# A change to a kernel

A Trainium2 kernel in raw Bass. Each change is traced through the code before it is run; then its result is given, and at the end why.

## The inputs

From the reference program:

~~~python
D_MODEL = 1024
BATCH = 1
SEQ = 512
DEPTH = 2
N_META = 16
NORM_EPS = 1e-6
SSM_D_INNER = 2 * D_MODEL
SSM_HEAD_DIM = 64
SSM_HEADS = SSM_D_INNER // SSM_HEAD_DIM
SSM_GROUPS = 4
SSM_HEADS_PER_GROUP = SSM_HEADS // SSM_GROUPS
SSM_STATE = 128
SSM_CONV = 4
SSM_CHUNK = 256
SSM_CONV_DIM = SSM_D_INNER + 2 * SSM_GROUPS * SSM_STATE
SSM_IN_DIM = SSM_D_INNER + SSM_CONV_DIM + SSM_HEADS
SB_HEAD_DIM = 64
SB_HEADS = D_MODEL // SB_HEAD_DIM
SB_WIDTH = SB_HEADS * SB_HEAD_DIM
SB_Q_BLOCK = 128
D_FF = 256 * ((8 * D_MODEL // 3 + 255) // 256)
FFN_CONV = 3
HEAD_DIM = 64
FOX_HEADS = 8
RET_HEADS = 8
FOX_WIDTH = FOX_HEADS * HEAD_DIM
RET_WIDTH = RET_HEADS * HEAD_DIM
EVEN_MIX_WIDTH = FOX_WIDTH + RET_WIDTH
FOX_Q_BLOCK = 128
RET_CHUNK = 128
EVEN_SIZES = (FOX_WIDTH, FOX_WIDTH, FOX_WIDTH, FOX_HEADS, RET_WIDTH, RET_WIDTH, RET_WIDTH, EVEN_MIX_WIDTH)
EVEN_IN = sum(EVEN_SIZES)
EVEN_SPLITS = tuple(int(v) for v in np.cumsum(EVEN_SIZES)[:-1])
NSA_HEADS = 16
def setup_inputs(seed=0):
    out = dict(first_inputs(seed))
    for name, value in second_inputs(seed + 1).items():
        if name != "x":
            out[name + "_2"] = value
    return out
def setup_inputs(seed=0):
    import zlib
    import numpy as np
    out = dict(_drawn_inputs(seed))
    spreads = {}
    factors = {'kv_norm': 4.857,
     'sb_norm': 8.0,
     'ffn_norm': 2.926,
     'ffn_conv_b': 2.876,
     'even_b_f_2': 42.352,
     'even_gn_g_2': 2.894,
     'odd_norm_g_2': 3.478,
     'odd_b_gate_2': 7.019,
     'odd_pe_k_2': 8.0,
     'odd_pe_v_2': 3.523}
    for name, (base, spread) in spreads.items():
        noise = np.random.default_rng([zlib.crc32(name.encode()), seed]).standard_normal(out[name].shape)
        drawn = base * np.exp(spread * noise) if base else spread * noise
        out[name] = jnp.asarray(drawn.astype(out[name].dtype))
    for name, factor in factors.items():
        out[name] = (out[name] * factor).astype(out[name].dtype)
    return out
~~~

## The kernel

This version passes the check below. Parts that the changes do not touch are left out, as marked.

~~~python
from contextlib import ExitStack
import numpy as np
import concourse.bass as bass
from concourse import mybir
F32 = mybir.dt.float32
ACT = mybir.ActivationFunctionType
ALU = mybir.AluOpType
AX = mybir.AxisListType
P = 128
D = 1024
KD = D // P
META = 16
S = 512
L = META + S
LH = L // 2
BANK = 512
EPS = 1e-6
GN_EPS = 1e-5
BIG = 1e30
# ... lines 20 to 22 left out
DI = 2048
# ... lines 24 to 28 left out
DH = 64
FOXH = 8
RETH = 8
NH = 16
# ... lines 33 to 35 left out
R = 4
# ... lines 37 to 40 left out
WEIGHT_GAIN = {"sbk": "kv_norm", "sbv": "kv_norm", "sbq": "sb_norm"}
def layout(fields):
    at, out = 0, {}
# ... lines 44 to 61 left out
def ssd_order():
# ... lines 63 to 78 left out
    order = [("dt", 0, 0), ("stat", 0, 0)] + projections(0) + [("dtt", 0, 0), ("z", 0, 0), ("end", 0, 0)]
# ... lines 80 to 84 left out
        last = g == GROUPS - 1
# ... lines 86 to 122 left out
TILES = [("ssd", len(SSD_M)), ("ffn0a", 22), ("down0a", 8), ("ffn0b", 22), ("down0b", 8),
# ... lines 124 to 128 left out
         ("od_vs", 4), ("od_vw", 4), ("od_z", 8), ("ck", 2), ("ck2", 1), ("cv", 2), ("cv2", 1), ("oout", 8)]
SPLIT_RUNS = [("ssd", "od_z"), ("oout", "oout")]
SBU = 3 * SBH // 2
SBW = 1360
TOP = 17.0
# ... lines 134 to 142 stand in the diff
        out[name] = at
        at += n
    return out, at
U0, N_UNITS = bases(STREAM)
M0, N_TILES = bases(TILES)
# ... lines 148 to 151 left out
for _stage, _units in STREAM:
    for _i, (_a, _b) in enumerate(SPLIT_RUNS):
# ... lines 154 to 163 left out
def build(nc, x_in, stream, down, params_in, tables_in, out):
    ctx = ExitStack()
    with ctx:
        def sb(name, shape):
            return ctx.enter_context(nc.sbuf_tensor(name, shape, F32))
# ... lines 169 to 176 left out
        def sem(name):
            if name not in sems:
                sems[name] = ctx.enter_context(nc.semaphore(name))
            return sems[name]
# ... lines 181 to 184 left out
        sq = sb("sq", [P, 2, L])
        sd = sb("sd", [P, L])
# ... lines 187 to 191 left out
        arena, arena_at = sb_at("arena", [P, ARENA])
        ident_b = ctx.enter_context(nc.sbuf_tensor("ident_b", [P, P], mybir.dt.bfloat16))
        hidden_b = ctx.enter_context(nc.sbuf_tensor("hidden_b", [P, P], mybir.dt.bfloat16))
        PS = [ctx.enter_context(nc.psum_tensor(f"PS{i}", [P, 2 * BANK], F32)) for i in range(2)]
        PC = ctx.enter_context(nc.psum_tensor("PC", [P, 2, BANK], F32))
        PD = ctx.enter_context(nc.psum_tensor("PD", [P, 2, BANK], F32))
        def prm(name, rows=P):
            at, n = PARAMS[name]
            return par[0:rows, at:at + n]
# ... lines 201 to 221 left out
        def r32(ap, first=None):
            for at, cols, t in rounded[ap.tensor.name]:
                if at == first or first is None and at <= ap.offset < at + cols:
                    return bass.AP(tensor=t, offset=ap.offset - at if at else ap.offset,
                                   ap=((cols, P),) + tuple(ap.ap)[1:])
        def split(ap, first=None):
            return r32(ap, first).bitcast(F32)
# ... lines 229 to 232 left out
        yh, yl = (arena[:, n * KD * S:(n + 1) * KD * S].rearrange("p (k l) -> p k l", k=KD) for n in range(2))
# ... lines 234 to 250 left out
        ident, ones = prm("ident"), prm("ones")
# ... lines 252 to 255 left out
        w_ready = [sem(f"w_ready{r}") for r in range(R)]
# ... lines 257 to 284 left out
        def signal(eng, *what):
            eng.drain()
            for s in what:
                eng.sem_inc(s, 1)
        def slot_of(stage, r):
            return (N0[stage] + r) % R
        def tile_wait(eng, stage, it, per, j):
            eng.wait_ge(ps_full, it * per + M0[stage] + j + 1)
# ... lines 293 to 296 left out
        def acquire(eng, stage, it, per, j):
            assert per % 2 == 0 or isinstance(it, int) and it == 0
            eng.wait_ge(free_of(stage, j), it * (per // 2) + (M0[stage] + j) // 2 + 1)
# ... lines 300 to 330 left out
        ev = carve([("q", 8, S), ("k", 8, S), ("vf", 4, S), ("vr", 4, S), ("z", 8, S), ("negc", S), ("NB", 2, S),
                    ("decay", 2, S), ("go", S), ("gd", S), ("mean", P), ("nm", 4, 4), ("rs", 4, 4), ("X", 4, 2, S),
                    ("PT", 2, 2, S)])
        def mix_pair(n):
            return n // 6, n % 6 < 3, n % 3
        def mix_parts(n):
            _, ret, part = mix_pair(n)
            tiles = ([(0, 0)], [(1, 0), (3, 384)], [(2, 0)]) if ret else ([(3, 0)], [(2, 0), (0, 384)], [(1, 0)])
            return [(a, at, S - P * a if ret else P * (a + 1)) for a, at in tiles[part]]
        def mix_s(n, e):
            return PS[n % 2][:, e * BANK:(e + 1) * BANK]
        def part_of(n):
            return 3 * (n // 6) + max(n % 6 - 3, 0), 3 * (n // 6) + min(n % 6, 3)
# ... lines 344 to 362 stand in the diff
        uv = uT[:, :, 0:S]
        ffn = carve([("act", DK, L), ("acth", DK, L), ("rawg", FCONV - 1 + L), ("rawv", FCONV - 1 + L), ("cg", L), ("cvv", L)])
        NORM = {n: i for i, n in enumerate(["ffn0", "sb", "ffn1", "even", "odd", "last"])}
        H_BASE = {n: 8 * i for n, i in NORM.items()}
        U_BASE = {n: 8 * i for n, i in NORM.items()}
        HI_BASE = {"ffn0": 0, "sb": 8, "ffn1": 16, "even": 24, "odd": 32}
        SQ_BASE = {"ffn0": 0, "sb": 8, "ffn1": 16, "even": 24, "odd": 40, "last": 48}
# ... lines 370 to 376 left out
        def _(sp):
            def load_stage(stage, n, first_unit=0):
# ... lines 379 to 382 left out
                def load(it, r, first):
                    if in_run:
                        h = H0[stage] + r
                        slot, ready = raw_slot(h), raw_ready[h % HS]
                        if run_start and first and r < HS:
                            sp.wait_ge(ps_full, M0[stage])
                        elif not first or h >= HS:
                            done, value = rest_done(h - 2)
                            sp.wait_ge(done, value if first else it * R + value)
                    else:
# ... lines 393 to 400 left out
                        elif stage == "cv":
                            sp.wait_ge(ps_full, M0["ck"])
                        elif before in RUN_OF:
                            sp.wait_ge(ps_full, M0[stage])
                        elif n_ >= R:
                            sp.wait_ge(ps_full, used_up(U0[stage] + r - R))
# ... lines 407 to 432 left out
            for stage, n in STREAM:
# ... lines 434 to 443 left out
                if stage == "od_vw":
                    sp.wait_ge(sem("pad2"), 1)
                    for which, (raw, moved) in enumerate((("kc", 1), ("vc", 1), ("ks", 0), ("kw", 0))):
                        sp.wait_ge(sem("odk_full"), 2 * which + 2)
                        for gg in range(NG):
                            src = odr[raw][DH * (gg % 2):DH * (gg % 2) + DH, gg // 2, :]
                            dst = od["A2"][:, which, gg, :] if moved else od["ksd" if raw == "ks" else "kwd"][:, gg, :]
                            sp.dma_start(dst[0:DH, 0:S], src).then_inc(sem("dup"), 16)
                            sp.dma_start(dst[DH:P, 0:S - moved], src[:, moved:S]).then_inc(sem("dup"), 16)
# ... lines 453 to 462 left out
        def _(pe):
# ... lines 464 to 502 left out
            def unit_ready(stage, it, r):
                if stage in RUN_OF:
                    done, value = rest_done(H0[stage] + r)
                    pe.wait_ge(done, it * R + value)
                else:
                    pe.wait_ge(w_ready[slot_of(stage, r)], 16 * it + 16 * ((N0[stage] + r) // R + 1))
# ... lines 509 to 675 left out
            neg_tri, neg_ones = prm("neg_tri"), prm("neg_ones")
            def sb_scores(u):
# ... lines 678 to 680 left out
                def part(e, a, key, n, q0, q1, start):
# ... lines 682 to 712 left out
            def sb_sums(u):
                def add(e, a, w, rhs):
# ... lines 715 to 772 left out
            def mix_scores(n):
                t, ret, part = mix_pair(n)
# ... lines 775 to 807 left out
            def fox_outputs(n):
                t, _, part = mix_pair(n)
# ... lines 810 to 823 left out
            def ret_outputs(n):
                t, _, part = mix_pair(n)
# ... lines 826 to 842 left out
            def group_mean(t, which):
# ... lines 844 to 846 left out
                mm(PD[:, 1, :], ev["mean"], ev["go"], start=True, stop=True).then_inc(sem("gm_full"), 1)
# ... lines 848 to 869 left out
            project_units("eout", 4, yl, yh, (sem("y_full"), [2 * k + 1 if k < 4 else 2 * k - 8 for k in range(KD)]))
# ... lines 871 to 884 left out
            for which, stage in enumerate(("ck", "cv")):
# ... lines 886 to 902 left out
                else:
                    for g in range(NG):
                        for hid in range(2):
                            last = mm(t[:, g * DH:(g + 1) * DH], od["h1v"][:, hid, g, :, :].rearrange("p a b -> p (a b)"),
                                      prm("wv2").rearrange("p (a m) -> p a m", a=2)[:, hid, :], start=hid == 0, stop=hid == 1)
                last.then_inc(ps_full, 1)
            pe.wait_ge(sem("od_full"), 5)
            def odd_scores(n):
# ... lines 911 to 917 stand in the diff
                                rows = slice(DH * e, DH * e + DH)
                                c = (4 * j + a) * CB
                                last = mm(odd_s(n, e)[:, c:c + CB], od["q"][rows, 2 * t + j, a * P:(a + 1) * P],
                                          od["kcmp"][rows, t * CB:(t + 1) * CB], start=True, stop=True)
                else:
                    for m, (b, a, at, w) in enumerate(odd_tiles(n)):
                        for e in range(2):
                            rows = slice(DH * e, DH * e + DH)
                            last = mm(odd_s(n, e)[:, at:at + w], od["q"][rows, t, a * P:(a + 1) * P],
                                      od["kwd" if b else "ksd"][rows, t // 2, 0:w], start=m == 0, stop=True,
                                      skip_group_check=m > 0)
                last.then_inc(sem("ns_s"), 1)
            def odd_transposes(n):
                f, c = odd_before(n)
                pe.wait_ge(sem("ns_c0"), f)
                if ODD[n][0] == "blocks":
                    pe.wait_ge(sem("cp_full"), c + 1)
                    for a in range(4):
                        last = nc.tensor.transpose(PC[:, 0, a * P:(a + 1) * P], od_x[:, n % 4, 1, a * P:(a + 1) * P], ident)
                    last.then_inc(sem("ct_full"), 1)
                    return
# ... lines 939 to 976 stand in the diff
                if n and ODD[n - 1][0] == "pair":
                    odd_outputs(n - 1)
            project_units("oout", 4, yl, yh, (sem("y_full"), 8))
            stats("last", S)
        @block.scalar
        def _(act):
            A = nc.scalar.activation
            act.wait_ge(loaded, 16)
            def hand_over(name, h, k, high=None):
                width = h.shape[2]
                act.wait_ge(h_upd, H_BASE[name] + k + 1)
                if high is not None:
                    A(r32(high[:, k, 0:width]), h[:, k, :], ACT.Copy, scale=gain_of(name, k)).then_inc(sem("uh_full"), 1)
# ... lines 990 to 995 left out
                else:
                    if k >= 2:
                        act.wait_ge(sem("sq_seen"), SQ_BASE[name] + k - 1)
                    A(sq[:, k % 2, 0:width], h[:, k, :], ACT.Square).then_inc(sq_full, 1)
            def deviation(name, width, tokens=False):
                pc = PC[:, :, :].rearrange("p a b -> p (a b)")
                v0 = V0 if width == L else 0
                bias = prm("eps2" if name == "even" else "eps")
# ... lines 1004 to 1015 left out
            def high_part(stage, it, r):
# ... lines 1017 to 1022 left out
                act.wait_ge(raw_ready[h % HS], it * (R // HS) * 16 + 16 * (h // HS + 1))
                if real in WEIGHT_GAIN:
                    for k in range(KD):
                        cols = slice(256 * k, 256 * k + 256)
                        last = A(r32(high_slot(h)[:, cols]), raw_slot(h)[:, cols], ACT.Copy,
                                 scale=prm(WEIGHT_GAIN[real])[:, k:k + 1])
                    last.then_inc(sem("high_full"), 1)
                else:
                    A(r32(high_slot(h)[:, 0:width]), raw_slot(h)[:, 0:width], ACT.Copy).then_inc(sem("high_full"), 1)
# ... lines 1032 to 1044 left out
            for k in range(KD):
                if k % 2 == 0:
                    act.wait_ge(sem(f"x_in{k // 2}"), 16)
                A(r32(uh[:, k, :]), hT[:, k, :], ACT.Copy, scale=prm("ssd_norm")[:, k:k + 1]).then_inc(sem("uh0_full"), 1)
                if k >= 2:
                    act.wait_ge(sem("sum_seen"), k - 1)
                A(sq[:, k % 2, :], hT[:, k, :], ACT.Square).then_inc(sem("square_full"), 1)
            high_part("ssd", 0, 1)
            def act_step(what, g, j):
# ... lines 1054 to 1056 left out
                if what == "dt":
                    act.wait_ge(sem("sum0_full"), 1)
                    A(sd[:, :], sums, ACT.Sqrt, bias=prm("eps"), scale=1.0 / D)
                    signal(act, sem("sd0_full"))
# ... lines 1061 to 1068 left out
                    signal(act, sem("sp_full"))
# ... lines 1070 to 1077 left out
                elif what == "end":
# ... lines 1079 to 1081 left out
                    A(ssd["w2"][:, 1:5, :], ssd["w2"][:, 1:5, :], ACT.Exp).then_inc(sem("w2_exp"), 1)
                    A(ssd["dC"][:, :, :], t[:, 0:160].rearrange("p (a b) -> p a b", a=5), ACT.Exp).then_inc(free, 1)
                    A(ssd["eacs"][:, 1:5, :], ssd["acsT"][:, 1:5, :], ACT.Exp).then_inc(sem("dc_full"), 1)
                elif what == "bt":
# ... lines 1086 to 1088 left out
                    signal(act, sem("btok_full"), free)
                elif what == "l0":
                    act.wait_ge(sem("l0_full"), g + 1)
                    A(ssd["L0"][0:META, :, :], ssd["L0"][0:META, :, :], ACT.Exp).then_inc(sem("l0_exp"), 1)
                elif what == "decay":
                    act.wait_ge(sem("dm_full"), HPG * g + j + 1)
                    A(decays(j), decays(j), ACT.Exp).then_inc(sem("dm_exp"), 1)
                elif what == "yt":
# ... lines 1097 to 1099 left out
                    A(sq[:, j % 2, :], x_of(g)[:, j, :], ACT.Square).then_inc(sem("gsq_full"), 1)
                elif what == "gs":
                    act.wait_ge(ps_full, M + 1)
                    A(ssd["GA"], t[:, V0:V0 + L], ACT.Sqrt, bias=prm("eps"), scale=1.0 / 512)
                    signal(act, sem("gsd_full"), free)
                elif what == "rc":
                    for q in range(4):
                        act.wait_ge(sem("y3_full"), 4 * g + q + 1)
                        A(r32(y_high(g)[:, q, :], 0), x_of(g)[:, q, :], ACT.Copy).then_inc(sem("yh_full"), 1)
# ... lines 1109 to 1115 left out
            def ffn_act(i):
                deviation(f"ffn{i}", L)
                act.wait_ge(sem("fpad"), i + 1)
                for half, part in enumerate("ab"):
                    stage = f"ffn{i}{part}"
                    n0 = DK * (2 * i + half)
                    for r in range(DK):
                        for m, raw in ((0, "rawg"), (1, "rawv")):
                            if raw_tile(i, half, r, m) >= 0:
                                tile_wait(act, stage, 0, 2 * R, 2 * r + m)
                                A(ffn[raw][:, FCONV - 1:], tile_of(stage, 2 * r + m)[:, V0:V0 + L], ACT.Copy)
                                signal(act, raw_full, free_of(stage, 2 * r + m))
                        tile_wait(act, stage, 0, 2 * R, 2 * r + 1)
# ... lines 1129 to 1142 left out
            def evacuate_v(stage, n_units, tokens, dst, done):
                tt = -(-tokens // P)
                for r in range(n_units):
                    for t in range(tt):
                        n = min(P, tokens - t * P)
                        tile_wait(act, stage, 0, 2, r * tt + t)
                        A(dst[0:n, t, 256 * r:256 * (r + 1)], tile_of(stage, r * tt + t)[0:n, 0:256], ACT.Copy,
                          scale=rstd_t[0:n, t:t + 1]).then_inc(free_of(stage, r * tt + t), 1)
                    high_next(stage, 0, r)
                signal(act, sem(done))
# ... lines 1153 to 1158 left out
            def sb_softplus(u):
                for e in range(2):
                    a_ = sbm["A"][:, e, sb_zone(u)]
                    act.wait_ge(sem("z_top"), 2 * u + e + 1)
                    A(a_, a_, ACT.Exp).then_inc(sem("z_exp"), 1)
                for e in range(2):
                    a_ = sbm["A"][:, e, sb_zone(u)]
                    act.wait_ge(sem("z_exp"), 2 * u + e + 1)
                    A(a_, a_, ACT.Ln, bias=1.0).then_inc(sem("l_full"), 1)
            def sb_weights(u):
                for e in range(2):
                    act.wait_ge(sem("c_full"), 2 * u + e + 1)
                    A(sbm["W"][:, e, sb_zone(u)], sb_z(u, e), ACT.Exp).then_inc(sem("w_exp"), 1)
            def sb_high(j):
                act.wait_ge(sem("o_full"), j + 1)
                A(r32(oh[:, j, :], 0), sb_out(j), ACT.Copy).then_inc(sem("oT_high"), 1)
# ... lines 1175 to 1195 left out
            signal(act, sem("fl_l"))
# ... lines 1197 to 1201 left out
            def silu_z(stage, z, base):
# ... lines 1203 to 1207 left out
                signal(act, sem("z_full2"))
            silu_z("ev_z", ev["z"], 0)
            nc.scalar.preload_act_table_set("natural_log_exp_and_others")
            def fox_exp(n):
                f = part_of(n)[0]
                act.wait_ge(sem("fx_x"), f + 1)
                for e in range(2):
# ... lines 1215 to 1218 left out
                    signal(act, sem("fx_e"))
            def fox_copy(n):
# ... lines 1221 to 1223 left out
                A(ev["PT"][:, n % 2, 1, 0:used], PC[:, 1, 0:used], ACT.Copy).then_inc(sem("fx_c1"), 1)
            def forget_copy(t):
                if t:
                    act.wait_ge(sem("fx_x"), 3 * t)
                for e in range(2):
                    act.wait_ge(sem("nb_ps"), 2 * t + e + 1)
                    A(ev["NB"][:, e, :], PC[:, e, :], ACT.Copy).then_inc(sem("nb_full"), 1)
            def mix_high(c, k):
                act.wait_ge(sem("y_raw"), c + 1)
                A(r32(yh[:, k, :], 0), sq[:, c % 2, 0:S], ACT.Copy).then_inc(sem("y_high"), 1)
            for n in range(MIX + 2):
# ... lines 1235 to 1241 left out
                if n % 6 == 2:
                    act.wait_ge(sem("ro_full"), t + 1)
                    A(ev["go"], PD[:, 1, :], ACT.Copy).then_inc(sem("go_full"), 1)
# ... lines 1245 to 1247 left out
                if n % 6 == 4:
                    act.wait_ge(sem("gm_full"), 2 * t + 2)
                    A(ev["go"], PD[:, 1, :], ACT.Ln, bias=prm("gn_eps")).then_inc(sem("gl_full"), 1)
                    act.wait_ge(sem("gl_full"), t + 1)
                    A(ev["go"], ev["go"], ACT.Exp, scale=-0.5).then_inc(sem("gr_full"), 1)
# ... lines 1253 to 1261 left out
            signal(act, sem("gates_full"))
# ... lines 1263 to 1268 left out
            for which, stage in enumerate(("ck", "cv")):
                for hid in range(2):
# ... lines 1271 to 1283 left out
                    signal(act, free_of(stage, hid), sem("h1_full"))
                tile_wait(act, stage + "2", 0, 2, 0)
                t = tile_of(stage + "2", 0)
                if which == 0:
                    A(od["kcmp"], t[:, 0:P], ACT.Copy)
                else:
                    act.wait_ge(sem("vbd_zero"), 1)
                    for i in range(4):
                        rows = slice(CB * i, CB * (i + 1))
                        A(od["Vbd"][rows, :, i * DH:(i + 1) * DH], t[rows, 0:256].rearrange("p (g d) -> p g d", g=NG), ACT.Copy)
                signal(act, free_of(stage + "2", 0), sem("od_full"))
# ... lines 1295 to 1312 stand in the diff
                    return
                act.wait_ge(sem("ns_t"), 2 * f + 2)
# ... lines 1315 to 1329 stand in the diff
            deviation("last", S)
        @block.vector
        def _(dve):
            V = nc.vector
            for b in range(2):
# ... lines 1335 to 1338 left out
            def take_over(name, h, k, low=None, high=None):
                width = h.shape[2]
                if low is not None:
                    dve.wait_ge(sem("uh_full"), HI_BASE[name] + k + 1)
                    V.scalar_tensor_tensor(r32(low[:, k, 0:width]), h[:, k, :], gain_of(name, k),
                                           split(high[:, k, 0:width]), ALU.mult, ALU.subtract).then_inc(u_full, 1)
                acc, squared = sd[:, 0:width], sq[:, k % 2, 0:width]
                if name == "even":
                    for n, (acc, eps) in enumerate(((sd[:, 0:S], 0.0), (sq[:, 1, 0:S], 0.0))):
# ... lines 1348 to 1352 left out
                        signal(dve, sem("sq_seen"))
                else:
# ... lines 1355 to 1359 left out
                    elif k > 1:
                        V.tensor_tensor(acc, acc, squared, ALU.add)
                        signal(dve, sem("sq_seen"))
                if k == KD - 1:
                    if name == "even":
                        V.scalar_tensor_tensor(sd[:, 0:S], sq[:, 1, 0:S], EPS, sd[:, 0:S], ALU.mult, ALU.add)
                    signal(dve, sem("total_full"))
            def inverse(name, width, tokens=False):
                dve.wait_ge(sd_full, NORM[name] + 1)
                V.reciprocal(rstd[:, 0:width], sd[:, 0:width])
                if tokens:
# ... lines 1371 to 1374 left out
                    signal(dve, sem("rstd_full"))
# ... lines 1376 to 1397 left out
            for k in range(KD):
# ... lines 1399 to 1401 left out
                V.scalar_tensor_tensor(r32(uT[:, k, :]), hT[:, k, :], prm("ssd_norm")[:, k:k + 1], split(uh[:, k, :]),
                                       ALU.mult, ALU.subtract).then_inc(sem("u0_full"), 1)
# ... lines 1404 to 1408 left out
                elif k > 1:
                    V.tensor_tensor(sd[:, :], sd[:, :], sq[:, k % 2, :], ALU.add)
                    signal(dve, sem("sum_seen"))
# ... lines 1412 to 1417 left out
            def dve_step(what, g, j):
# ... lines 1419 to 1421 left out
                if what == "dt":
# ... lines 1423 to 1431 left out
                    signal(dve, sem("dtv_full"), ps_free[dt_M % 2])
# ... lines 1433 to 1460 left out
                elif what == "z":
                    dve.wait_ge(ps_full, M + 1)
                    V.tensor_tensor(Zs[:, j, :], t[:, V0:V0 + L], rstd[:, :], ALU.mult)
                    signal(dve, sem("zraw_full"), free)
# ... lines 1465 to 1468 left out
                elif what == "dtt":
# ... lines 1470 to 1474 left out
                    signal(dve, sem("acsT_full"), free)
                elif what == "end":
                    dve.wait_ge(ps_full, M + 1)
                    V.tensor_tensor(ssd["w2"][0:META, 0, :], t[0:META, 0:32], ssd["acsT"][0:META, 0, :], ALU.subtract)
                    V.tensor_tensor(ssd["w2"][:, 1:5, :], t[:, 32:160].rearrange("p (a b) -> p a b", a=4),
                                    ssd["acsT"][:, 1:5, :], ALU.subtract).then_inc(sem("wdiff_full"), 1)
# ... lines 1481 to 1683 left out
            signal(dve, sem("tails_full"))
# ... lines 1685 to 1688 left out
            scaled("sbq", 8, sbm["qT"], L, DH ** -0.5, sem("qkv_full"),
# ... lines 1690 to 1693 left out
                    V.tensor_scalar(sbm["A"][:, e, sb_zone(u)], sb_z(u, e), TOP, None, ALU.min).then_inc(sem("z_top"), 1)
# ... lines 1695 to 1716 left out
            scaled("ev_qf", 4, ev["q"][:, 0:4, :], S, DH ** -0.5, sem("ev_full"))
# ... lines 1718 to 1729 left out
            signal(dve, sem("fl_v"), free_of("ev_f", 0))
# ... lines 1731 to 1736 left out
            signal(dve, sem("negc_full"))
# ... lines 1738 to 1745 left out
            def mix_x(n):
                t, ret, _ = mix_pair(n)
# ... lines 1748 to 1759 left out
                for e in range(2):
                    for m, (a, at, w) in enumerate(mix_parts(n)):
                        c = 2 * e + m
                        V.tensor_tensor_reduce(out=ev["X"][:, n % 4, e, at:at + w], in0=mix_s(n, e)[:, at:at + w],
                                               in1=ev["NB"][:, e, 0:w], scale=-1.0, scalar=3e38, op0=ALU.add, op1=ALU.min,
                                               accum_out=ev["nm"][:, n % 4, c:c + 1])
                signal(dve, sem("fx_x"))
            def fox_copy(n):
# ... lines 1768 to 1770 left out
                V.tensor_copy(ev["PT"][:, n % 2, 0, 0:used], PC[:, 0, 0:used]).then_inc(sem("fx_c0"), 1)
            def mix_low(c, k):
                dve.wait_ge(sem("y_high"), c + 1)
                V.tensor_tensor(r32(yl[:, k, :], 0), sq[:, c % 2, 0:S], split(yh[:, k, :], 0), ALU.subtract
                                ).then_inc(sem("y_full"), 1)
# ... lines 1776 to 1778 left out
            for n in range(MIX + 3):
# ... lines 1780 to 1784 left out
                if n % 6 == 3:
                    dve.wait_ge(sem("gm_full"), 2 * t + 1)
                    V.tensor_tensor(ev["gd"], ev["go"], PD[:, 1, :], ALU.subtract).then_inc(sem("gd_full"), 1)
                if n % 6 == 5:
                    dve.wait_ge(sem("gr_full"), t + 1)
# ... lines 1790 to 1795 left out
                if n >= 6 and n % 6 == 1:
                    dve.wait_ge(sem("fo_full"), t)
                    V.tensor_tensor(sq[:, 1, 0:S], PD[:, 0, :], ev["z"][:, t - 1, :], ALU.mult).then_inc(sem("y_raw"), 1)
# ... lines 1799 to 1806 left out
            signal(dve, sem("pad2"))
            scaled("od_q", 8, od["q"], S, DH ** -0.5, sem("od_full"))
            tile_wait(dve, "od_g", 0, 2, 0)
            for a in range(4):
                V.scalar_tensor_tensor(od["gates"][:, :, a], tile_of("od_g", 0)[:, a * 48:(a + 1) * 48], rstd_t[:, a:a + 1],
                                       prm("b_gate"), ALU.mult, ALU.add)
            signal(dve, sem("g_full"), free_of("od_g", 0))
# ... lines 1814 to 1817 left out
            scaled("od_z", 8, od["z"], S, each=sem("zs_full"),
                   then=lambda j: dve.wait_ge(sem("dup"), 16 * 8 * NG) if j == 5 else None)
            V.memset(od["Vbd"][:, :, :], 0.0)
            signal(dve, sem("vbd_zero"))
            dve.wait_ge(sem("cmp_in"), 16)
# ... lines 1823 to 1834 stand in the diff
                                    PS[n % 2].rearrange("p (e k) -> p e k", e=2)[:, :, 0:256]
                                    .rearrange("p e (j c) -> p e j c", j=2),
                                    od["cmp_bias"][:, 4 * t:4 * t + 4, :].rearrange("p (j e) c -> p e j c", j=2), ALU.add
                                    ).then_inc(sem("ns_x"), 1)
                    dve.drain()
                    X3 = X.rearrange("p (a c) -> p a c", a=16)
                    V.tensor_reduce(od["mxc"], X3, AX.X, ALU.max)
                    dve.drain()
                    V.tensor_tensor(X3, X3, od["mxc"].unsqueeze(2).to_broadcast([P, 16, CB]), ALU.subtract
                                    ).then_inc(sem("cx_full"), 1)
                    return
                if u == 0:
                    dve.wait_ge(sem("nt_full"), t + 1)
                for e in range(2):
                    for m, (_, _, at, w) in enumerate(odd_tiles(n)):
                        i = 2 * e + m
                        V.tensor_tensor_reduce(out=od_x[:, n % 4, e, at:at + w], in0=odd_s(n, e)[:, at:at + w],
                                               in1=od_table[:, t % 2, e, S - w:S], scale=-1.0, scalar=3e38, op0=ALU.add,
                                               op1=ALU.min, accum_out=od["nm"][:, n % 4, i:i + 1])
                signal(dve, sem("ns_x"))
            def odd_sum(n):
                if n >= len(ODD) or ODD[n][0] != "blocks":
                    return
                _, c = odd_before(n)
                dve.wait_ge(sem("cx_exp"), c + 1)
                V.tensor_reduce(od["rsc"], od_x[:, n % 4, 0, :].rearrange("p (a c) -> p a c", a=16), AX.X, ALU.add
                                ).then_inc(sem("cs_sum"), 1)
            for n in range(3):
# ... lines 1863 to 1885 stand in the diff
                V.scalar_tensor_tensor(uv[:, k, :], h2[:, k, :], prm("final_g")[:, k:k + 1], rstd[:, 0:S],
                                       ALU.mult, ALU.mult).then_inc(sem("out_full"), 1)
        @block.gpsimd
        def _(pool):
            G = nc.gpsimd
# ... lines 1891 to 1905 left out
            def rests(first, last, skip=0, units=None):
                names = [stage for stage, _ in STREAM if stage in RUN_OF]
                for stage in names[names.index(first):names.index(last) + 1]:
# ... lines 1909 to 1913 left out
                    def body(it, count):
                        for r in range(count):
                            pool.wait_ge(sem("high_full"), it * R + H0[stage] + r + 1)
# ... lines 1917 to 1924 left out
            def sb_later(j, e, zone):
                sp_, u_ = sbm["SP"][:, e, :], sbm["U"][:, e, :]
                pool.wait_ge(sem("sp_full2"), 6 * j + 2 * zone + e + 1)
                if zone == 0:
# ... lines 1929 to 1934 left out
                    G.tensor_tensor(u_[:, 272:416], sp_[:, 128:272], u_[:, 0:144], ALU.add).then_inc(sem("later"), 1)
                else:
                    G.tensor_copy(u_[:, 416:544], sp_[:, 432:560])
                    pool.wait_ge(sem("later"), 4 * j + e + 1)
                    G.tensor_tensor(u_[:, 544:816], sp_[:, 560:832], u_[:, 144:416], ALU.add).then_inc(sem("later"), 1)
# ... lines 1940 to 1951 left out
                        G.tensor_tensor(r, r, prm("neg_ones")[:, 0:len(parts)], ALU.pow)
# ... lines 1953 to 1959 left out
            pool.wait_ge(ps_full, M0["ck"])
# ... lines 1961 to 1970 left out
            for n, (kind, t, u) in enumerate(ODD):
                f, c = odd_before(n)
                if kind == "blocks":
                    pool.wait_ge(sem("cs_sum"), c + 1)
                    G.tensor_tensor(od["rsc"], od["rsc"], prm("neg_ones")[:, 0:16], ALU.pow)
                    pool.drain()
                    G.tensor_tensor(od["cfc"].rearrange("p (i a) -> p i a", i=4), od["rsc"].rearrange("p (i a) -> p i a", i=4),
                                    od["cg"][:, 4 * t:4 * t + 4, :], ALU.mult)
                    pool.drain()
                    G.tensor_tensor(od_x[:, n % 4, 1, :].rearrange("p (a i c) -> p i a c", a=4, i=4),
                                    od_x[:, n % 4, 0, :].rearrange("p (i a c) -> p i a c", i=4, a=4),
# ... lines 1982 to 1997 stand in the diff
                    piece(H0["oout"] + (f - 10) // PIECES, (f - 10) % PIECES)
            rests("oout", "oout", skip=HS)
TILES_PER_UNIT = {"sbv": 5, "down0a": 1, "down0b": 1, "down1a": 1, "down1b": 1, "ev_vf": 4, "ev_vr": 4, "od_vs": 4,
                  "od_vw": 4, "ck": 1, "cv": 1}
# ... lines 2002 to 2004 left out
def pack(i):
# ... lines 2006 to 2029 left out
    od = i["odd_w_in_2"][0]
# ... lines 2031 to 2042 left out
        at, n = PARAMS[name]
# ... lines 2044 to 2051 left out
    order = np.concatenate([np.arange(DI, DI + 1024), np.arange(DI)])
# ... lines 2053 to 2098 left out
    bias = np.where(ok[:, None], -slopes[None, :, None, None] * (t - c_end).astype(f)[:, None], f(-BIG))
# ... lines 2100 to 2115 left out
~~~

## The check

Each version is built for the chip and then run in the instruction-level simulator with its race detector on. The run must end, and the outputs must be finite and agree with the reference within bounds. A version can fail by a data race, a semaphore race, a deadlock, NaN or inf, wrong values, a read of memory that it has not written, or a refusal by the build. The simulator fills memory that was never written with NaN and refuses most reads of bytes that still belong to an earlier tile.

## Change 1, to the kernel above

~~~diff
--- before.py
+++ after.py
@@ -134,9 +134,15 @@
 CW = CB + 1
 A2W = 16 * CB + 32
 MIX = 24
-ODD = [part for t in range(NH // 2)
-       for part in ([("blocks", t // 2, 0)] if t % 2 == 0 else []) + [("pair", t, u) for u in range(5)]]
-ODD_TILES = [[(0, 3, 0)], [(0, 2, 0), (0, 0, 384)], [(1, 3, 0)], [(1, 2, 0), (1, 0, 384)], [(0, 1, 0), (1, 1, 256)]]
+def odd_order():
+    order = []
+    for t in range(NH // 2 + 1):
+        u = [[("pair", t, i)] if t < NH // 2 else [] for i in range(5)]
+        last = [[("outs", t - 1, i)] if t else [] for i in range(2)]
+        order += u[0] + u[1] + last[0] + u[2] + last[1] + u[3] + ([("blocks", t // 2, 0)] if t % 2 == 0 and u[0] else []) + u[4]
+    return order
+ODD = odd_order()
+ODD_TILES = [[(0, 3, 0)], [(0, 2, 0), (0, 0, 384)], [(0, 1, 0), (1, 1, 256)], [(1, 3, 0)], [(1, 2, 0), (1, 0, 384)]]
 def bases(pairs):
     at, out = 0, {}
     for name, n in pairs:
@@ -344,19 +350,19 @@
         od = carve([("q", 8, S), ("z", 8, S), ("A2", 2, NG, A2W), ("ksd", NG, S), ("kwd", NG, S), ("vs", 4, 256), ("vw", 4, 256),
                     ("gates", 48, 4), ("cmp_bias", NH, P), ("h1", 2, P), ("h1v", 2, NG, 4, CB), ("kcmp", P), ("Vbd", NG, 256),
                     ("PT", 2, 2, S), ("PTc", S), ("hb", 4), ("mxc", 16), ("rsc", 16), ("cfc", 16), ("cg", NH, 4),
-                    ("nm", 4, 4), ("rs", 4, 4)])
+                    ("nm", 4, 4), ("rs", 2, 2, 8), ("R", S)])
         od_small = 2 * 8 * S + 2 * NG * A2W + 2 * NG * S + 2 * 4 * 256 + 48 * 4
         odr = {name: arena[:, at:at + 2 * S].rearrange("p (k l) -> p k l", k=2)
                for name, at in (("kc", 14 * S), ("vc", od_small), ("ks", od_small + 2 * S), ("kw", od_small + 4 * S))}
         od_x = arena[:, 16 * S:24 * S].rearrange("p (n e c) -> p n e c", n=4, e=2)
         uT_flat = uT[:, :, :].rearrange("p k l -> p (k l)")
         od_table = uT_flat[:, 0:4 * S].rearrange("p (n e c) -> p n e c", n=2, e=2)
-        od_diag = uT_flat[:, 4 * S:8 * S].rearrange("p (n e m c) -> p n e m c", n=4, e=2, m=2)
         def odd_before(n):
-            pairs = sum(kind == "pair" for kind, _, _ in ODD[:n])
-            return pairs, n - pairs
+            return tuple(sum(kind == of for kind, _, _ in ODD[:n]) for of in ("pair", "blocks"))
         def odd_tiles(n):
             return [(b, a, at, P * (a + 1)) for b, a, at in ODD_TILES[ODD[n][2]]]
+        def odd_sums(t, b, a, e):
+            return od["rs"][:, t % 2, b, 2 * a + e:2 * a + e + 1]
         def odd_s(n, e):
             return PS[n % 2][:, e * BANK:(e + 1) * BANK]
         h2 = hT[:, :, META:L]
@@ -911,7 +917,16 @@
                 kind, t, u = ODD[n]
                 if n >= 2:
                     pe.wait_ge(sem("ns_x"), n - 1)
-                if kind == "blocks":
+                if kind == "outs":
+                    pe.wait_ge(sem("gr_full"), 2 * t + u + 1)
+                    for a in range(4):
+                        for e in range(2):
+                            last = mm(odd_s(n, 0)[DH * e:DH * e + DH, a * P:(a + 1) * P],
+                                      odd_sums(t, u, a, e).to_broadcast([P, DH]), ident, start=True, stop=True)
+                    if u == 0:
+                        pe.wait_ge(sem("cpt_full"), t // 2 + 1)
+                        last = mm(odd_s(n, 1), od["Vbd"][:, t // 2, P * (t % 2):P * (t % 2) + P], od["PTc"], start=True, stop=True)
+                elif kind == "blocks":
                     for j in range(2):
                         for a in range(4):
                             for e in range(2):
@@ -939,38 +954,34 @@
                 pe.wait_ge(sem("ns_c1"), f)
                 pe.wait_ge(sem("cpt_full"), c)
                 for e in range(2):
-                    pe.wait_ge(sem("ns_p"), 2 * f + e + 1)
-                    for m, (_, a, at, w) in enumerate(odd_tiles(n)):
-                        for k in range(at, at + w, P):
-                            last = mm(PC[:, e, k:k + P], od_x[:, n % 4, e, k:k + P], od_diag[:, f % 4, e, m, :],
-                                      start=True, stop=True)
+                    pe.wait_ge(sem("ns_e"), 2 * f + e + 1)
+                    for k in range(0, S, P):
+                        last = nc.tensor.transpose(PC[:, e, k:k + P], od_x[:, n % 4, e, k:k + P], ident)
                     last.then_inc(sem("ns_t"), 1)
             def odd_outputs(n):
                 _, t, u = ODD[n]
                 f, _ = odd_before(n)
                 g = t // 2
-                if u == 0:
-                    if t >= 2:
-                        pe.wait_ge(sem("ny_raw"), t - 1)
-                    pe.wait_ge(sem("cpt_full"), g + 1)
-                    mm(PD[:, t % 2, :], od["Vbd"][:, g, P * (t % 2):P * (t % 2) + P], od["PTc"], start=True, stop=True)
+                if u in (0, 2) and t:
+                    pe.wait_ge(sem("no_read"), 2 * t - 1 + u // 2)
                 pe.wait_ge(sem("ns_c0"), f + 1)
                 pe.wait_ge(sem("ns_c1"), f + 1)
                 for branch, a, at, w in odd_tiles(n):
                     for b in range(a + 1):
                         for e in range(2):
-                            last = mm(PD[DH * e:DH * e + DH, t % 2, a * P:(a + 1) * P],
+                            last = mm(PD[DH * e:DH * e + DH, branch, a * P:(a + 1) * P],
                                       od["vw" if branch else "vs"][:, b, g * DH:(g + 1) * DH],
-                                      od["PT"][:, f % 2, e, at + b * P:at + (b + 1) * P], start=False, stop=True,
+                                      od["PT"][:, f % 2, e, at + b * P:at + (b + 1) * P],
+                                      start=b == 0 and (a == 3 and branch == 0 or a == 1 and branch == 1), stop=True,
                                       skip_group_check=True)
-                if u == 4:
+                if u in (2, 4):
                     last.then_inc(sem("no_full"), 1)
             for n in range(2):
                 acquire(pe, "oout", 0, 2, n)
             for n in range(3):
                 odd_scores(n)
             for n in range(len(ODD) + 1):
-                if n < len(ODD):
+                if n < len(ODD) and ODD[n][0] != "outs":
                     odd_transposes(n)
                 if n + 3 < len(ODD):
                     odd_scores(n + 3)
@@ -1295,18 +1306,28 @@
             nc.scalar.preload_act_table_set("natural_log_exp_and_others")
             def odd_exp(n):
                 f, c = odd_before(n)
+                if ODD[n][0] == "outs":
+                    if ODD[n][2] == 0:
+                        act.wait_ge(sem("ns_s"), n + 1)
+                        A(sd[:, 0:S], odd_s(n, 0), ACT.Copy).then_inc(sem("ns_r"), 1)
+                    return
                 if ODD[n][0] == "blocks":
                     act.wait_ge(sem("cx_full"), c + 1)
                     A(od_x[:, n % 4, 0, :], od_x[:, n % 4, 0, :], ACT.Exp).then_inc(sem("cx_exp"), 1)
                     return
                 act.wait_ge(sem("ns_x"), n + 1)
+                t, u = ODD[n][1:]
+                if u == 0 and t >= 2:
+                    act.wait_ge(sem("ns_s"), ODD.index(("outs", t - 2, 1)) + 1)
                 for e in range(2):
-                    for m, (_, _, at, w) in enumerate(odd_tiles(n)):
+                    for m, (b, a, at, w) in enumerate(odd_tiles(n)):
                         x, i = od_x[:, n % 4, e, at:at + w], 2 * e + m
-                        A(x, x, ACT.Exp, bias=od["nm"][:, n % 4, i:i + 1], scale=-1.0, accum_out=od["rs"][:, n % 4, i:i + 1])
+                        A(x, x, ACT.Exp, bias=od["nm"][:, n % 4, i:i + 1], scale=-1.0, accum_out=odd_sums(t, b, a, e))
                     signal(act, sem("ns_e"))
             def odd_copy(n):
                 f, c = odd_before(n)
+                if ODD[n][0] == "outs":
+                    return
                 if ODD[n][0] == "blocks":
                     act.wait_ge(sem("ct_full"), c + 1)
                     A(od["PTc"], PC[:, 0, :], ACT.Copy).then_inc(sem("cpt_full"), 1)
@@ -1315,15 +1336,15 @@
                 A(od["PT"][:, f % 2, 1, :], PC[:, 1, :], ACT.Copy).then_inc(sem("ns_c1"), 1)
             for n in range(3):
                 odd_exp(n)
-            for n in range(len(ODD) + 3):
+            for n in range(len(ODD)):
                 if n < len(ODD):
                     odd_copy(n)
                 if n + 3 < len(ODD):
                     odd_exp(n + 3)
-                if n >= 3 and ODD[n - 3][0] == "pair" and ODD[n - 3][2] == 4:
-                    t = ODD[n - 3][1]
+                if n < len(ODD) and ODD[n][0] == "outs" and ODD[n][2]:
+                    t = ODD[n][1]
                     act.wait_ge(sem("ny_raw"), t + 1)
-                    A(r32(yh[:, t, :], 0), sq[:, t % 2, 0:S], ACT.Copy).then_inc(sem("ny_high"), 1)
+                    A(r32(yh[:, t, :], 0), sq[:, 0, 0:S], ACT.Copy).then_inc(sem("ny_high"), 1)
                 if n in (8, 10):
                     high_part("oout", 0, n // 2 - 4)
             watch("oout", 8, 2, lambda k: hand_over("last", h2, k))
@@ -1823,12 +1844,22 @@
             def odd_x(n):
                 kind, t, u = ODD[n]
                 dve.wait_ge(sem("ns_s"), n + 1)
-                if n >= 4:
-                    f, c = odd_before(n - 4)
-                    if ODD[n - 4][0] == "blocks":
-                        dve.wait_ge(sem("ct_full"), c + 1)
+                if kind == "outs":
+                    dve.wait_ge(sem("no_full"), 2 * t + u + 1)
+                    if u == 0 and t:
+                        dve.wait_ge(sem("y_full"), 8 + t)
+                    if u == 0:
+                        dve.wait_ge(sem("ns_r"), t + 1)
                     else:
-                        dve.wait_ge(sem("ns_t"), 2 * f + 2)
+                        V.tensor_copy(od["R"], odd_s(n, 0))
+                        dve.drain()
+                    last = V.tensor_tensor(sq[:, u, 0:S], PD[:, u, :], od["R"] if u else sd[:, 0:S], ALU.mult)
+                    last.then_inc(sem("no_read"), 1)
+                    if u == 0:
+                        dve.drain()
+                        last = V.tensor_tensor(sq[:, 0, 0:S], sq[:, 0, 0:S], odd_s(n, 1), ALU.add)
+                    signal(dve, sem("ns_x"))
+                    return
                 if kind == "blocks":
                     X = od_x[:, n % 4, 0, :]
                     V.tensor_tensor(X.rearrange("p (j e c) -> p e j c", j=2, e=2),
@@ -1863,23 +1894,14 @@
                 odd_x(n)
             odd_sum(0)
             dve.wait_ge(sem("z_full2"), 2)
-            for n in range(len(ODD) + 4):
-                if n < len(ODD) and ODD[n][0] == "pair":
+            for n in range(len(ODD)):
+                if ODD[n][0] == "pair":
                     f, _ = odd_before(n)
                     dve.wait_ge(sem("ns_t"), 2 * f + 1)
                     V.tensor_copy(od["PT"][:, f % 2, 0, :], PC[:, 0, :]).then_inc(sem("ns_c0"), 1)
                 if n + 3 < len(ODD):
                     odd_x(n + 3)
                 odd_sum(n + 2)
-                if n >= 2 and n - 2 < len(ODD) and ODD[n - 2][0] == "pair" and ODD[n - 2][2] == 4:
-                    t = ODD[n - 2][1]
-                    dve.wait_ge(sem("no_full"), t + 1)
-                    V.tensor_tensor(sq[:, t % 2, 0:S], PD[:, t % 2, :], od["z"][:, t, :], ALU.mult).then_inc(sem("ny_raw"), 1)
-                if n >= 4 and n - 4 < len(ODD) and ODD[n - 4][0] == "pair" and ODD[n - 4][2] == 4:
-                    t = ODD[n - 4][1]
-                    dve.wait_ge(sem("ny_high"), t + 1)
-                    V.tensor_tensor(r32(yl[:, t, :], 0), sq[:, t % 2, 0:S], split(yh[:, t, :], 0), ALU.subtract
-                                    ).then_inc(sem("y_full"), 1)
             residual("oout", "last", h2)
             inverse("last", S)
             for k in range(KD):
@@ -1982,16 +2004,25 @@
                                     od["cfc"].rearrange("p (i a) -> p i a", i=4).unsqueeze(3).to_broadcast([P, 4, 4, CB]),
                                     ALU.mult).then_inc(sem("cp_full"), 1)
                     continue
-                for e in range(2):
-                    pool.wait_ge(sem("ns_e"), 2 * f + e + 1)
-                    tiles = odd_tiles(n)
-                    r = od["rs"][:, n % 4, 2 * e:2 * e + len(tiles)]
-                    G.tensor_tensor(r, r, prm("neg_ones")[:, 0:len(tiles)], ALU.pow)
+                if kind == "outs":
+                    if u:
+                        pool.wait_ge(sem("ns_x"), n + 1)
+                        y = sq[:, 0, 0:S]
+                        G.tensor_tensor(y, y, sq[:, 1, 0:S], ALU.add)
+                        pool.drain()
+                        G.tensor_tensor(y, y, od["z"][:, t, :], ALU.mult).then_inc(sem("ny_raw"), 1)
+                        pool.wait_ge(sem("ny_high"), t + 1)
+                        G.tensor_tensor(r32(yl[:, t, :], 0), y, split(yh[:, t, :], 0), ALU.subtract).then_inc(sem("y_full"), 1)
+                    continue
+                if u in (2, 4):
+                    pool.wait_ge(sem("ns_e"), 2 * f + 2)
+                    b = u // 2 - 1
+                    r = od["rs"][:, t % 2, b, :]
+                    G.tensor_tensor(r, r, prm("neg_ones")[:, 0:8], ALU.pow)
                     pool.drain()
-                    for m, (b, a, _, _) in enumerate(tiles):
-                        gate = od["gates"][:, 3 * (2 * t + e) + 1 + b, a:a + 1]
-                        last = G.tensor_scalar(od_diag[:, f % 4, e, m, :], ident, r[:, m:m + 1], gate, ALU.mult, ALU.mult)
-                    last.then_inc(sem("ns_p"), 1)
+                    gate = od["gates"][:, 6 * t:6 * t + 6, :].rearrange("p (e b) a -> p b a e", e=2)[:, 1 + b, :, :]
+                    r = r.rearrange("p (a e) -> p a e", a=4)
+                    G.tensor_tensor(r, r, gate, ALU.mult).then_inc(sem("gr_full"), 1)
                 if u == 4 and t + 2 < NH // 2:
                     odd_tables(t + 2)
                 if 10 <= f < 10 + HS * PIECES:
~~~

### Trace

1. The hunks, in order.
 - `ODD` gains "outs" items and a new order; `ODD_TILES` is reordered.
 - `carve`: `rs` becomes (2, 2, 8), `R` is added, `od_diag` goes.
 - PE `odd_scores`: "outs" items write PS[n % 2] from `rs`, waiting on `gr_full`.
 - PE transposes use `ident` and `ns_e`; `odd_outputs` uses PD banks by branch, with `no_read` and `no_full`.
 - ACT: `sd` copy with `ns_r`, sums into `rs`, `yh` copy moved.
 - DVE `odd_x`: "outs" branch on `no_full`, `y_full`, `ns_r`; the ring waits on `ct_full` and `ns_t` go.
 - DVE loop: the old output blocks go.
 - Pool: reciprocals and gates in `rs`, `gr_full`, the y sum, `yl`.

2. The order by hand. t = 0 gives (0,0) at 0, (0,1) at 1, (0,2) at 2, (0,3) at 3, blocks at 4, (0,4) at 5. t = 1 gives pairs at 6 and 7, outs(0,0) at 8, (1,2) at 9, outs(0,1) at 10, pairs at 11 and 12. Item counts are 6 for t = 0, 7 for odd t, 8 for t = 2, 4, 6 and 2 for t = 8: 6 + 28 + 24 + 2 = 60. The end is (7,2) at 54, outs(6,1) at 55, (7,3) at 56, (7,4) at 57, outs(7,0) at 58, outs(7,1) at 59.

3. Does the sum layout cover all row blocks? Branch 0 gets a = 3, then 2 and 0, then 1 at u = 2. Branch 1 gets a = 1 at u = 2, 3 at u = 3, 2 and 0 at u = 4. Pool acts at u = 2 and u = 4 after `ns_e` reaches 2f + 2, so all eight columns of a branch are written first. The slot t % 2 is reused only after `ns_s` passes outs(t-2,1). That closes.

4. Is PD accumulation sound? `start` is set at a = 3, b = 0 for branch 0 and at a = 1, b = 0 for branch 1, which are the first matmuls of each bank and, through e, of each pair of quadrants. The Trainium skill's PSUM page says such a start clears the bits of the whole bank on the written quadrants, so later columns overwrite first and then add. Bank reuse waits on `no_read`: 2t - 1 at u = 0, 2t at u = 2. Closed.

5. Are the new operands legal? DVE reads PD with `sd` or `od["R"]`, then `sq` with PS: one PSUM input each. Pool touches `sq`, `rs`, `neg_ones`, gates, `z`, `yl` and `yh`, all SBUF. The broadcast stationary column times `ident` puts rs[q] on 64 rows, as wanted. The Trainium skill does not speak of a zero step in the stationary operand. ACT reads PS bank 0 before DVE passes `ns_r`, so the banks do not collide.

6. Do the removed ring waits leave `od_x[:, n % 4]` open? `odd_x(n)` waits `ns_s >= n + 1`. PE issues scores(n) at loop n - 3, after transposes(n-3) and so after transposes(n-4). The Trainium skill's TensorE page says matmuls start and end in program order, so the read of n - 4 has ended. Closed.

7. Does `gr_full` start at zero here? `sem(name)` returns the stored semaphore for a repeated name. The even mixer has `A(ev["go"], ev["go"], ACT.Exp, scale=-0.5).then_inc(sem("gr_full"), 1)` at n % 6 == 4, that is n = 4, 10, 16, 22: four increments. The new PE wait `2 * t + u + 1` has no base, so outs(0,0), outs(0,1), outs(1,0) and outs(1,1), with values 1 to 4, pass on the old counts. No clear is printed.

8. Does something else order them? For outs(0,0), PE waits `cp_full >= 1` in transposes(4), and Pool raises it after its item 2 work and drains. That one is covered by chance. For outs(0,1), PE issues scores(10) at loop 7 and reads rs[:, 0, 1, :], which Pool rewrites at item 5. By then PE has waited on `ns_e`, `ns_c0`, `ns_c1`, `cpt_full` and `ns_x`, none of which comes after Pool's item 5. So a read and a write stand unordered. Pool only needs `ns_e` for item 5, while PE has needed it for item 7, so the values may well be ready in practice. This is a fault, but the bytes can be right on a given schedule.

9. Do the middle "outs" items progress? outs(0,1) at 10 is met by DVE at loop 7 and waits `no_full >= 2`, given by `odd_outputs(5)` at PE loop 6, whose DVE copy came at loop 5. outs(0,0) at 8 is met at DVE loop 5 and needs `no_full >= 1` from `odd_outputs(2)` at PE loop 3. Both close. Pool's stop on `ny_high` at item 10 needs ACT loop 10, which needs `odd_x(13)` at DVE loop 10; that closes too.

10. Does the same hold at the tail? DVE meets outs(7,0), item 58, at loop 55. It needs `no_full >= 15` from `odd_outputs(54)` at PE loop 55, and the copy of pair 54 was made at DVE loop 54. That passes.

11. DVE meets outs(7,1), item 59, at loop 56 through `odd_x(n + 3)`. The line `dve.wait_ge(sem("no_full"), 2 * t + u + 1)` asks for 16. The increments are one per pair with `u in (2, 4)`, sixteen in all, and the sixteenth is `odd_outputs(57)`, pair (7,4), at PE loop 58.

12. That call waits `ns_c0 >= f + 1`. Pair 57 is the last of 40 pairs, so f = 39 and the value is 40. The fortieth `ns_c0` comes from `V.tensor_copy(od["PT"][:, f % 2, 0, :], PC[:, 0, :])` at DVE loop 57. DVE is still stopped in loop 56, inside `odd_x(59)`. The copy waits for the item and the item waits for the copy.

13. Can an earlier `no_full` count break the ring? The passing code waited `no_full >= t + 1` with one increment per t, so the base is zero. In middle rounds two or more pairs stand between (t,4) and outs(t,1); at t = 8 all the `u` lists are empty, leaving outs(7,1) only two places behind (7,4), inside the look-ahead of three. The cycle closes on every schedule.

14. Ranking. The stop at DVE loop 56 does not depend on timing. The `gr_full` base of four leaves an unordered pair that comes earlier in program order, and a detector may name it first; its timing usually falls the right way. The forecast is a deadlock between DVE at outs(7,1) and PE at the outputs of (7,4), with a data race on `rs` as the rival.

Verdict before the run: it deadlocks (chance of passing: 3 in 100).

### Result

The version failed with a data race.

~~~text
RaceCondition: Single-core race (core 0)
READ(arena) without proper synchronization with prior op WRITE(arena) which is Pool instruction #744, but this READ is only synchronized with Pool instructions through #742.
Prior Instruction I-24973 :  PL TensorTensor out=[dt.float32@arena_set+26060:[[30864, 128], [1, 8]]] in=[dt.float32@arena_set+26060:[[30864, 128], [1, 8]], dt.float32@arena_set+18696:[[30864, 128], [1, 4], [12, 2]]] op=AluOpType.mult  update:S[gr_full]++1
Current Instruction I-15883 :  PE Matmult wait:S[gr_full]>=2 out=[dt.float32@PS0_set:[[1024, 64], [1, 128]]] in=[dt.float32@par_set+421:[[3946, 128], [1, 128]], dt.float32@arena_set+26060:[[30864, 128], [0, 64]]] start_tensor_calc=True stop_tensor_calc=True tile_size=(128, 64) tile_position=(0, 0) 
~~~

## Trying a fix

Steps 7 and 8 found this: `gr_full>=2` is the wait of outs(0,1), met by the even mixer's four increments, while Pool #744, the gated product on `arena_set+26060`, is unordered. The wait needs base `MIX // 6`. Steps 10 to 13 and `project_units` also need mending: DVE defers item 59; PE waits for its `ns_x`.

~~~diff
--- before.py
+++ after.py
@@ -919,5 +919,5 @@
                     pe.wait_ge(sem("ns_x"), n - 1)
                 if kind == "outs":
-                    pe.wait_ge(sem("gr_full"), 2 * t + u + 1)
+                    pe.wait_ge(sem("gr_full"), MIX // 6 + 2 * t + u + 1)
                     for a in range(4):
                         for e in range(2):
@@ -988,4 +988,5 @@
                 if n and ODD[n - 1][0] == "pair":
                     odd_outputs(n - 1)
+            pe.wait_ge(sem("ns_x"), len(ODD))
             project_units("oout", 4, yl, yh, (sem("y_full"), 8))
             stats("last", S)
@@ -1900,7 +1901,8 @@
                     dve.wait_ge(sem("ns_t"), 2 * f + 1)
                     V.tensor_copy(od["PT"][:, f % 2, 0, :], PC[:, 0, :]).then_inc(sem("ns_c0"), 1)
-                if n + 3 < len(ODD):
+                if n + 4 < len(ODD):
                     odd_x(n + 3)
                 odd_sum(n + 2)
+            odd_x(len(ODD) - 1)
             residual("oout", "last", h2)
             inverse("last", S)
~~~

With base 4, each outs item waits for Pool's own product. Item 59 now follows the fortieth `ns_c0`, so the sixteenth `no_full` can arrive. PE's closing wait keeps the projection off PS until DVE has read the last two items; DVE needs nothing later from PE, so it adds no cycle. The remaining risks are a further increment of `gr_full` in left-out lines, a reused name such as `ns_r`, and an unordered use of `sd` or `sq` that the first race hid. Chance of passing: 77 in 100.

The patched version passed the check.

The run confirms that the base of four and the two tail edits together pass; the patched version was not run on a chip. It cures the race. The deferral of item 59 and PE's closing wait were not tested alone, and the latter rests on a guess at left-out lines: `tile_of` is not printed. That wait gives up any overlap of the `oout` projection with DVE's last items. Steps 11 to 13 hold the deadlock; step 10 passes.

## Why change 1 failed

A wait for at least a count does not order the waiter after a newer increment if older increments already meet it. `sem(name)` gives one object per name, so every new wait on `gr_full` was four short. Before the change only Pool used the reciprocals, and its products went to PE behind `ns_p`, counted from zero. A chip would be exposed too, since the Trainium skill says engines synchronise only through semaphores; the failing version was not run on one.

The trace in hindsight. Steps 7 and 8 found the fault; step 14 ranked it second, behind a deadlock at the tail, because its "timing usually falls the right way". That does not matter to a detector that asks for an ordering: the unordered read at item 10 comes long before DVE loop 56. Step 8's own list of PE waits already showed that no wait orders that read after Pool's write.

Step 7 names the waits that the old counts meet alone. The later waits on `gr_full` are affected too: each is met four increments early.

The deadlock of steps 11 to 13 recounts correctly (`no_full >= 16`, fortieth `ns_c0` at DVE loop 57), but no run showed it, because the race stopped the run of the failing version. The patched version does not have it: its DVE look-ahead ends at item 58, and `odd_x` is called for item 59 after the loop, behind the copy of pair (7,4).

To carry over. When a change waits on a semaphore name that an earlier stage also increments, add that stage's increments to the count, or use a name of its own, before trusting the wait. An unordered access early in the program is reported before a deadlock at its end, whatever the likely timing.
